# A change to a kernel

A Trainium2 kernel in raw Bass. Each change is traced through the code before it is run; then its result is given, and at the end why.

## The inputs

From the reference program:

~~~python
D_MODEL = 1024
BATCH = 1
SEQ = 256
DEPTH = 2
NORM_EPS = 1e-6
CONV_WIDTH = 4
DN_HEADS = 4
DN_HEAD_DIM = 128
DN_WIDTH = DN_HEADS * DN_HEAD_DIM
DN_CHUNK = 64
MB_HEADS = 4
MB_HEAD_DIM = 128
MB_WIDTH = MB_HEADS * MB_HEAD_DIM
MB_BLOCK = 256
MB_TOP_K = 3
MB_QUERY_BLOCK = 16
MB_SCALE = MB_HEAD_DIM ** -0.5
ROPE_THETA = 500000.0
ROPE_DIMS = MB_HEAD_DIM // 4
LRU_WIDTH = 512
LRU_GROUPS = 8
LRU_GROUP_DIM = LRU_WIDTH // LRU_GROUPS
LRU_C = 8.0
N_BRANCH = 3
FFN_HIDDEN = -(-8 * D_MODEL // (3 * 256)) * 256
IN_SPLIT_WIDTHS = (DN_WIDTH, DN_WIDTH, DN_WIDTH, DN_WIDTH, DN_HEADS, DN_HEADS,
                   MB_WIDTH, MB_WIDTH, MB_WIDTH, LRU_WIDTH, LRU_WIDTH, N_BRANCH * D_MODEL)
IN_COLS = sum(IN_SPLIT_WIDTHS)
kernel_name = 'hybrid_deltanet_moba_rglru_block'
~~~

## The kernel

This version passes the check below. Parts that the changes do not touch are left out, as marked.

~~~python
from contextlib import ExitStack
import numpy as np
import concourse.bass as bass
from concourse import mybir
F32 = mybir.dt.float32
F32R = mybir.dt.float32r
I32 = mybir.dt.int32
ALU = mybir.AluOpType
ACT = mybir.ActivationFunctionType
AX = mybir.AxisListType.X
P = 128
D = 1024
T = 256
L = 2
HEADS = 4
HD = 128
SUB = 64
TAPS = 4
EPS = 1e-6
FFN = 2816
KT = D // P
# ... lines 22 to 30 left out
RING = 5
AHEAD = RING - 1
TQ, TK, TV, TMQ, TMK, TMV, TLX, TLY, TZ, TG = 0, 4, 8, 12, 16, 20, 24, 28, 32, 36
# ... lines 34 to 36 left out
    at = 0
# ... lines 38 to 50 left out
class Signal:
    def __init__(self, sem, name, known):
        self.sem, self.name = sem, name
        self.marks = known.get(name, {})
        self.n, self.new, self.layer = 0, {}, -1
    def up(self, step=None, layer=None):
        self.n += 1
        if step is not None:
            self.mark(step, layer)
        return self.sem, 1
    def mark(self, step, layer=None):
        self.new[self.layer if layer is None else layer, step] = self.n
    def at(self, layer, step):
        return self.sem, self.marks.get((layer, step), 1)
    def last(self, back=0):
        return self.sem, self.n - back
def build(nc, wstream, params, consts, norms, final, x_in, xt_in, ab_in, out, known):
    ctx = ExitStack()
    with ctx:
        def sb(name, shape, dt=F32):
            return ctx.enter_context(nc.sbuf_tensor(name, shape, dt))
        def sem(name):
            return ctx.enter_context(nc.semaphore(name))
# ... lines 74 to 93 left out
        Kend = sb("Kend", [P, HEADS, HD])
        small = sb("small", [P, 300])
        wab = sb("wab", [P, KT, 16], F32R)
        rab = sb("rab", [P, L, KT, 8])
        bank = [ctx.enter_context(nc.psum_tensor(f"bank{i}", [P, 512], F32)) for i in range(8)]
        loaded_raw = [sem(f"loaded_raw{i}") for i in range(RING)]
        loaded_xt = [sem(f"loaded_xt{i}") for i in range(4)]
        loaded_x, loaded_final = sem("loaded_x"), sem("loaded_final")
        loaded_con, loaded_nrm, loaded_par, loaded_ab = (sem(n) for n in ("loaded_con", "loaded_nrm", "loaded_par", "loaded_ab"))
        stored = sem("stored")
# ... lines 104 to 110 stand in the diff
        def p_(name, i=0, n=1, p=slice(0, P)):
# ... lines 112 to 118 stand in the diff
                        ("vsc", 8), ("qe", 8), ("ro", 8), ("n0", 16), ("n1", 16)]:
            sm[name] = small[:, at:at + n]
            at += n
        assert at <= 300
        def tiles(t, n, p=slice(0, P)):
            return proj[p, t:t + n, :]
        def flat(ap):
            return ap.rearrange("p a b -> p (a b)")
        def mat(t):
            return flat(tiles(t, 2)).rearrange("p (g c) -> p g c", g=8)
        def wide(t, n):
            return flat(tiles(t, n)).rearrange("p (g c) -> p g c", c=P)
        def over(ap, n):
            return ap.unsqueeze(1).broadcast_to([ap.shape[0], n, ap.shape[1]])
        def each(ap, n):
            return ap.unsqueeze(2).broadcast_to([ap.shape[0], ap.shape[1], n])
        ROT, AB, E1, NC, N01, CM, XM = 48, 44, 36, 40, 42, 44, 46
        SQJ = 48
        PR, PT, VTOK = 48, 54, 8
        S1, WB, VN0, VN1, O1, OJ, OZ, ZT = 36, 16, 18, 38, 20, 8, 4, 4
        XC, TR, TI, A0, UU, HS = 12, 52, 0, 24, 20, 52
        MIX = 0
        XT, JUNK, FINAL = 52, 44, TZ
        lower, upper = slice(0, 64), slice(64, 128)
        halves = ((0, lower), (1, upper))
        def b3(i, g):
            return bank[i][:, :].rearrange("p (g c) -> p g c", g=g)
# ... lines 146 to 179 left out
        def _(sp):
            def load(m):
                if m >= RING:
                    sp.wait_ge(*DV.at("w", ("lo", m - RING)))
                sp.dma_start(raw_of(m), wstream[m // 2, :, (m % 2) * HALF:(m % 2 + 1) * HALF]).then_inc(loaded_raw[m % RING], 16)
            sp.dma_start(nrm[:, :], norms).then_inc(loaded_nrm, 16)
            for p in range(4):
                sp.dma_start(tiles(XT + 2 * p, 2), xt_in[:, 2 * p:2 * p + 2, :]).then_inc(loaded_xt[p], 16)
                if p < 2:
                    load(p)
            sp.dma_start(rab[:, :, :, :], ab_in).then_inc(loaded_ab, 16)
            load(2)
            load(3)
            sp.dma_start(x[:, :, :], x_in).then_inc(loaded_x, 16)
            load(4)
            sp.dma_start(con[:, :], consts).then_inc(loaded_con, 16)
            for l in range(L):
                if l:
                    sp.wait_ge(*AC.at(l - 1, ("gates", 29)))
                    sp.wait_ge(*DV.at(l - 1, ("mixed", 3)))
                sp.dma_start(par[:, :], params[l]).then_inc(loaded_par, 16)
                for k in range(NH):
                    if l * NH + k + RING < NM:
                        load(l * NH + k + RING)
                    if l == L - 1 and k == 2 * FFN0:
                        sp.wait_ge(*DV.at(l, ("mixed", 3)))
                        sp.dma_start(flat(tiles(FINAL, 4)), final).then_inc(loaded_final, 16)
            for t in range(2):
                for c in range(2):
                    sp.wait_ge(*DV.at(L, ("out", t, c)))
                    sp.dma_start(out[:, t, c * 512:(c + 1) * 512], x[:, t, c * 512:(c + 1) * 512]).then_inc(stored, 16)
            sp.wait_ge(stored, 64)
        @block.tensor
        def _(pe):
# ... lines 214 to 255 left out
            def gate_up(l, k, j, q):
                m = l * NH + k
                for t in range(2):
# ... lines 259 to 262 left out
                    for n in range(2):
                        kt, col = 2 * q + n, slice(n * 512, (n + 1) * 512)
                        if j == 0 and t == 0:
                            pe.wait_ge(*DV.at(l, ("ffn", "lo", kt)))
# ... lines 267 to 318 left out
            def side(l, k):
                if k == 2:
                    pe.wait_ge(loaded_con, 16)
                if k == 1:
                    pe.wait_ge(*DV.at(l, "wab"))
# ... lines 324 to 327 left out
                if k == 3:
                    norm_spread(l, "mix")
                    pe.wait_ge(*DV.at(l, "abrows"))
# ... lines 331 to 337 stand in the diff
                    pe.wait_ge(*DV.at(l, "gcol"))
                    for g in range(8):
                        ins = turn(4, g, sm["gcol"][:, g:g + 1].broadcast_to([P, P]))
                    ins.then_inc(*PE.up("gbc"))
# ... lines 342 to 347 left out
                if k == 13:
                    for g in range(8):
                        h, m = divmod(g, 2)
# ... lines 351 to 378 stand in the diff
                            for a, pa in halves:
# ... lines 380 to 397 stand in the diff
                if k == 26:
                    pe.wait_ge(*DV.at(l, "rope"))
# ... lines 400 to 404 left out
                if k == 28:
                    pe.wait_ge(*DV.at(l, "masked"))
# ... lines 407 to 417 left out
                if k == 32:
                    pe.wait_ge(*AC.at(l, "pcopy"))
                    vt, pt = wide(VTOK, 4), wide(PT, 6)
                    for h in range(HEADS):
                        d0 = bank[2 + h // 2][:, (h % 2) * T:(h % 2) * T + P]
                        d1 = bank[2 + h // 2][:, (h % 2) * T + P:(h % 2 + 1) * T]
                        exact(d0, vt[:, 2 * h, :], pt[:, h, :])
# ... lines 425 to 436 stand in the diff
                    ins.then_inc(*PE.up("state"))
# ... lines 438 to 457 stand in the diff
                    ins.then_inc(*PE.up("o1"))
                if k in (35, 37):
# ... lines 460 to 464 left out
                        pe.wait_ge(*AC.at(l, "tanh_i"))
# ... lines 466 to 472 stand in the diff
                            ins = turn(6, 2 * h + m, wide(OZ, 4)[:, 4 * m + h, :])
# ... lines 474 to 477 left out
            for l in range(L):
# ... lines 479 to 481 left out
                for k in range(NH):
# ... lines 483 to 487 left out
                    elif c < C_IN:
# ... lines 489 to 491 left out
                        if c == 0:
                            aw = lambda kt: pe.wait_ge(*DV.at(l, ("mix", "lo", kt)))
# ... lines 494 to 530 left out
        def _(act):
            def hi(m):
                act.wait_ge(*landed(m))
                if m >= RING:
                    act.wait_ge(*PE.at((m - RING) // NH, ("bulk", (m - RING) % NH)))
                act.copy(whi_of(m), raw_of(m)).then_inc(*AC.up(("hi", m), "w"))
            def x_norm(l, step, nidx):
                first = step == "mix" and l == 0
                for kt in range(KT):
                    if first and kt == 0:
                        act.wait_ge(loaded_nrm, 16)
                    if first and kt in (2, 4):
                        hi(kt // 2 - 1)
                    if kt % 2 == 0:
                        act.wait_ge(*((loaded_xt[kt // 2], 16) if first else PE.at(l, (step, "xT", kt // 2))))
# ... lines 546 to 563 stand in the diff
                if k == 5:
                    act.wait_ge(*DV.at(l, "aabs"))
                    act.activation(sm["e"], sm["vabs"], ACT.Exp, scale=-1.0).then_inc(*AC.up())
                    act.activation(sm["bcol"], sm["bcol"], ACT.Tanh, scale=0.5).then_inc(*AC.up("aexp"))
                if k in CONV_AT:
                    c = CONV_AT.index(k)
# ... lines 570 to 578 stand in the diff
                    act.wait_ge(*PE.at(l, ("kT", "qT")[k - 13]))
                    for g in range(8):
                        act.activation(wide(SQJ, 8)[:, 8 * (k - 13) + g, :], b3(b + g // 4, 4)[:, g % 4, :], ACT.Square,
# ... lines 582 to 591 stand in the diff
                        act.activation(Vb[:, g, :], b3(2 + g // 4, 4)[:, g % 4, :], ACT.Copy, scale=sm["vsc"][:, g:g + 1]).then_inc(*AC.up("vb"))
                if k in (27, 28):
# ... lines 594 to 596 left out
                    for t in (0, 1) if k == 27 else (2, 3):
                        act.activation(proj[:, XC + t, :], proj[:, TLX + t, :], ACT.Identity, bias=p_("convb", t),
                                       scale=p_("conv", TAPS * (12 + t) + 3)).then_inc(*AC.up(("xtap", t // 2)))
                if k + 1 in CONV_AT:
# ... lines 601 to 604 left out
                    for i in range(2):
                        act.activation(tmp[:, c % 2, i * T:(i + 1) * T], proj[:, 2 * c + i, :], ACT.Copy,
                                       scale=p_("conv", TAPS * (2 * c + i) + 3)).then_inc(*AC.up(("tap", c)))
                if k == 28:
                    act.wait_ge(*DV.at(l, "rowmax"))
                    pr = flat(tiles(PR, 6))
                    for g in range(8):
                        a, b = (g * P, g * P + P) if g < 4 else (512 + (g - 4) * T, 512 + (g - 3) * T)
                        act.activation(pr[:, a:b], pr[:, a:b], ACT.Exp, bias=sm["mx"][:, g:g + 1], scale=HD ** -0.5,
                                       accum_out=sm["rs"][:, g:g + 1]).then_inc(*AC.up())
                    AC.mark("exp")
                if k == 29:
                    act.wait_ge(*PE.at(l, "mvT"))
# ... lines 618 to 626 stand in the diff
                if k == 33:
                    act.wait_ge(*PE.at(l, "pv"))
                    for i in range(2):
                        act.copy(flat(bhi[:, 4 + 2 * i:6 + 2 * i, :]), bank[2 + i][:, :]).then_inc(*AC.up())
                    AC.mark("mbhi")
                if k == 36:
# ... lines 633 to 638 stand in the diff
                    w, dst, bias = (("wi", TI, "bih"), ("wr", TR, "brh"))[k - 37]
                    act.wait_ge(*PE.at(l, w))
                    for t in range(4):
# ... lines 642 to 648 stand in the diff
                        for h in range(HEADS):
# ... lines 650 to 680 stand in the diff
                if k % 2 == 0 and 18 <= c <= 29:
                    act.wait_ge(*DV.at(l, ("evac", c)))
                    for i in range(2):
                        t = 2 * c + i
                        act.activation(proj[:, t, :], proj[:, t, :], ACT.Tanh, bias=sm["bgh"][:, t - TG:t - TG + 1],
                                       scale=0.5).then_inc(*AC.up())
                    AC.mark(("gates", c))
                if 66 <= k <= 72 and (k - 66) % 6 == 0:
                    for f in range(2):
                        i = 2 * ((k - 66) // 6) + f
                        act.wait_ge(*DV.at(l, ("mixf", i)))
                        act.activation(ahi[:, 2 * i:2 * i + 2, :], tiles(MIX + 2 * i, 2), ACT.Copy, scale=0.5).then_inc(*AC.up(("mixhi", i)))
                if k == 2 * FFN0:
                    x_norm(l, "ffn", l * 2 + 1)
                for j in range(PAIRS):
                    if k == 2 * FFN0 + ffn_done(j):
                        if j == 0:
                            act.wait_ge(*DV.at(l, "scales"))
                        for t in range(2):
                            act.wait_ge(*PE.at(l, ("gu", j, t)))
                            act.activation(proj[:, TH + 2 * (j % 2) + t, :], gu_bank(j, t)[:, 0:256], ACT.Tanh,
                                           scale=sm["hr"][:, t:t + 1]).then_inc(*AC.up(("ftanh", j, t)))
                    if k == 2 * FFN0 + ffn_turned(j):
                        act.wait_ge(*PE.at(l, ("hT", j)))
                        act.copy(flat(bhi[:, 2 * (j % 2):2 * (j % 2) + 2, :]), bank[3][:, :]).then_inc(*AC.up(("hidhi", j)))
# ... lines 706 to 719 left out
            for t in range(2):
                act.wait_ge(*DV.at(L, ("mix", "x", t, 1)))
                squares("mix", t)
        @block.vector
        def _(dv):
            def step(ins, name=None):
                ins.then_inc(*DV.up(name))
                return DV.n
            def settle(back=0):
                dv.wait_ge(*DV.last(back))
            def lo(m):
                dv.wait_ge(*AC.at("w", ("hi", m)))
                dv.tensor_tensor(wlo_of(m), raw_of(m), whi_of(m), ALU.subtract).then_inc(*DV.up(("lo", m), "w"))
            def rsqrt(l, src, y, n, scale, eps, done):
# ... lines 734 to 737 left out
                for i in range(3):
                    settle()
                    step(dv.scalar_tensor_tensor(out=u, in0=y, scalar=-0.5, in1=y, op0=ALU.mult, op1=ALU.mult))
                    settle()
# ... lines 742 to 747 stand in the diff
                step(dv.reciprocal(acc, s2))
# ... lines 749 to 776 left out
            def x_norm(l, name, nidx):
                for kt in range(KT):
                    if name == "mix" and l == 0 and kt in (2, 4):
                        lo(kt // 2 - 1)
                    if kt % 2 == 0:
                        dv.wait_ge(*AC.at(l, (name, "hi", kt // 2)))
# ... lines 783 to 797 left out
            def evacuate(l, k):
                for c in (0, 1) if k == 4 else (k // 2 - 1,) if k % 2 == 0 and k > 4 and k // 2 <= C_IN else ():
# ... lines 800 to 804 left out
                    step(dv.tensor_tensor(tiles(2 * c, 2), in_bank(c)[:, :].rearrange("p (a b) -> p a b", a=2),
# ... lines 806 to 813 stand in the diff
                    step(dv.tensor_scalar(sm["brh"], p_("br", 0, 4), 0.5, None, ALU.mult))
# ... lines 815 to 834 left out
                if k == 8:
                    dv.wait_ge(*AC.at(l, "aexp"))
                    log1p(l, sm["e"], sm["s"], sm["s2"], sm["acc"])
                    step(dv.tensor_scalar(sm["bcol"], sm["bcol"], 0.5, 0.5, ALU.mult, ALU.add))
# ... lines 839 to 841 left out
                    step(dv.tensor_tensor(sm["g"].rearrange("p (h m) -> p h m", m=2), sm["acc"][:, 4:12].rearrange("p (h m) -> p h m", m=2),
# ... lines 843 to 851 stand in the diff
                    step(dv.scalar_tensor_tensor(out=flat(tiles(2 * c, 2)), in0=tmq[:, :], scalar=1.0, in1=tmp[:, c % 2, :],
                                                 op0=ALU.add, op1=ALU.mult), ("silu", c))
                if k in CONV_AT:
                    c = CONV_AT.index(k)
# ... lines 856 to 869 stand in the diff
                    settle()
# ... lines 871 to 887 stand in the diff
                        gs = slice(4 * b, 4 * b + 4)
                        for a, pa in halves:
                            cs = slice(SUB * a, SUB * a + SUB)
                            step(dv.tensor_tensor(mat(NC)[pa, gs, :], b3(4 + b, 4)[pa, :, cs], wide(E1, 4)[pa, gs, cs], ALU.mult))
                    for b in range(2):
                        gs = slice(4 * b, 4 * b + 4)
# ... lines 894 to 900 left out
                    step(dv.transpose(flat(Tm[:, :, :]), flat(Rm[:, :, :])), ("level", 0))
                if k == 18:
                    dv.wait_ge(*PE.at(l, "qk"))
# ... lines 904 to 915 stand in the diff
                        step(dv.tensor_tensor(Rm[:, :, :], Rm[:, :, :], b3(5, 8), ALU.subtract))
                        settle()
                        step(dv.transpose(flat(Tm[:, :, :]), flat(Rm[:, :, :])), ("level", i + 1))
                    else:
                        dv.wait_ge(*PE.at(l, ("RX", i)))
                        for a, pa in halves:
# ... lines 922 to 938 stand in the diff
                    for h in range(HEADS):
                        step(dv.scalar_tensor_tensor(out=wide(WB, 2)[:, h, :], in0=b3(7, 4)[:, h, :], scalar=sm["n1"][:, h:h + 1],
                                                     in1=Vb[:, 2 * h + 1, :], op0=ALU.mult, op1=ALU.add), "w")
                if k == 36:
                    for t in range(2):
# ... lines 944 to 957 stand in the diff
                    rsqrt(l, sm["sso"], sm["ro"], 8, 1.0, 0.0, None)
# ... lines 959 to 972 stand in the diff
                                                     in1=flat(bhi[:, 2 * i:2 * i + 2, :]).bitcast(F32), op0=ALU.mult, op1=ALU.subtract), "dn_out")
                if k in (18, 21):
                    r, s = (tiles(t + 4 * (k == 21), 4, slice(0, 32)) for t in (TMQ, ROT))
# ... lines 976 to 991 left out
                    step(dv.tensor_tensor(p0, b3(6, 4), over(c_("causal", 128), 4), ALU.add))
# ... lines 993 to 996 left out
                        step(dv.tensor_tensor(p1[:, :, P:T], s1[:, :, P:T], over(c_("causal", 128), 2), ALU.add), "masked")
                if k == 28:
                    pr = flat(tiles(PR, 6))
                    p0 = pr[:, 0:512].rearrange("p (h k) -> p h k", h=4)
                    dv.wait_ge(*DV.at(l, "masked"))
                    step(dv.tensor_reduce(sm["mx"][:, 0:4], p0, AX, ALU.max))
                    step(dv.tensor_reduce(sm["mx"][:, 4:8], pr[:, 512:1536].rearrange("p (h k) -> p h k", h=4), AX, ALU.max))
                    settle()
                    step(dv.tensor_scalar(sm["mx"], sm["mx"], -(HD ** -0.5), None, ALU.mult), "rowmax")
# ... lines 1006 to 1012 left out
                    step(dv.tensor_tensor(p0, p0, each(sm["rs"][:, 0:4], P), ALU.mult))
                    step(dv.tensor_tensor(p1, p1, each(sm["rs"][:, 4:8], T), ALU.mult), "probs")
                if k == 34:
                    dv.wait_ge(*AC.at(l, "mbhi"))
                    for i in range(2):
                        step(dv.tensor_tensor(flat(blo[:, 4 + 2 * i:6 + 2 * i, :]), bank[2 + i][:, :],
                                              flat(bhi[:, 4 + 2 * i:6 + 2 * i, :]), ALU.subtract), "mb_out")
                if k in (31, 32):
                    i = k - 31
# ... lines 1022 to 1061 stand in the diff
                c = k // 2 - 1 - C_IN
                if k % 2 == 0 and 0 <= c < C_Y:
                    hf, br = divmod(c, 3)
# ... lines 1065 to 1067 left out
                    for i in range(2):
                        f = 4 * hf + 2 * i
                        g, mx = flat(tiles(TG + 8 * br + f, 2)), flat(tiles(MIX + f, 2))
# ... lines 1071 to 1073 left out
                    if br:
                        settle()
                        for i in range(2):
                            f = 4 * hf + 2 * i
                            g, mx = flat(tiles(TG + 8 * br + f, 2)), flat(tiles(MIX + f, 2))
# ... lines 1079 to 1088 left out
                for j in range(PAIRS):
# ... lines 1090 to 1097 left out
                    if k == 2 * FFN0 + ffn_turned(j):
                        b = slice(2 * (j % 2), 2 * (j % 2) + 2)
                        dv.wait_ge(*AC.at(l, ("hidhi", j)))
                        step(dv.tensor_tensor(flat(blo[:, b, :]), bank[3][:, :], flat(bhi[:, b, :]).bitcast(F32), ALU.subtract), ("hidden", j))
            HSM = UU
            DV.layer = 0
# ... lines 1104 to 1111 stand in the diff
                    if k in (2, 2 * FFN0 + 2):
                        rnorm(l, "mix" if k == 2 else "ffn")
# ... lines 1114 to 1132 left out
            for t in range(2):
                dv.wait_ge(*AC.at(L, ("mix", "sq", t)))
                rsqrt(L, sm["ss"][:, t:t + 1], sm["nr"][:, t:t + 1], 1, 1.0 / D, EPS, "last_nr")
                settle()
                for c in range(2):
# ... lines 1138 to 1143 stand in the diff
def _constants():
    con = np.zeros((P, NCON), np.float32)
# ... lines 1146 to 1166 left out
def kernel(x, norm_mix, w_in, b_gate, dn_conv, dn_a_log, dn_dt_bias, dn_norm, dn_out, mb_out,
# ... lines 1168 to 1221 left out
    known = {}
    for _ in range(3):
        nc = bacc.Bacc("TRN2", target_bir_lowering=False, num_devices=1)
        args = [nc.dram_tensor(n, a.shape, mybir.dt.from_np(a.dtype), kind="ExternalInput").ap() for n, a in arrays.items()]
        o = nc.dram_tensor("out_dram", (P, 2, D), F32, kind="ExternalOutput").ap()
        known = build(nc, *args, o, known)
# ... lines 1228 to 1230 left out
~~~

## The check

Each version is built for the chip and then run in the instruction-level simulator with its race detector on. The run must end, and the outputs must be finite and agree with the reference within bounds. A version can fail by a data race, a semaphore race, a deadlock, NaN or inf, wrong values, a read of memory that it has not written, or a refusal by the build. The simulator fills memory that was never written with NaN and refuses most reads of bytes that still belong to an earlier tile.

## Change 1, to the kernel above

~~~diff
--- before.py
+++ after.py
@@ -104,7 +104,8 @@
         PE = Signal(sem("tensor_done"), "pe", known)
         DV = Signal(sem("vector_done"), "dv", known)
         AC = Signal(sem("scalar_done"), "ac", known)
-        signals = (PE, DV, AC)
+        PO = Signal(sem("gpsimd_done"), "po", known)
+        signals = (PE, DV, AC, PO)
         block = ctx.enter_context(nc.Block())
         def c_(name, n=None, p=slice(0, P)):
             return con[p, CON[name]:CON[name] + n]
@@ -112,7 +113,7 @@
             return par[p, OFF[name] + i:OFF[name] + i + n]
         sm = {}
         at = 0
-        for name, n in [("gcol", 8), ("bcol", 8), ("egc", 8), ("kes", 4), ("mx", 8), ("rs", 8),
+        for name, n in [("gcol", 8), ("bcol", 8), ("egc", 8), ("gneg", 8), ("mx", 8), ("rs", 8),
                         ("brh", 4), ("bih", 4), ("bgh", 24), ("sp2", 4), ("sp4n", 4), ("nwh", 1), ("anex", 4), ("hr", 2), ("s2r", 2),
                         ("v", 12), ("vabs", 12), ("e", 12), ("s", 12), ("s2", 12), ("acc", 12),
                         ("g", 8), ("ss", 2), ("nr", 2), ("ssk", 8), ("ssq", 8), ("sso", 8), ("kw", 8), ("kb", 8), ("kr", 8),
@@ -331,7 +332,7 @@
                     for m in range(2):
                         ins = exact(bank[3][:, T + 8 * m:T + 8 * m + 8], proj[0:16, AB, m * P:(m + 1) * P], c_("fold", 8, slice(0, 16)))
                     ins.then_inc(*PE.up("abT"))
-                if k == 9:
+                if k == 10:
                     pe.wait_ge(*DV.at(l, "grow"))
                     exact(bank[3][:, 0:8], c_("tri", P), sm["g"]).then_inc(*PE.up("gcum"))
                 if k == 11:
@@ -351,28 +352,28 @@
                         ins = turn(2, g, proj[:, TQ + h, m * P:(m + 1) * P])
                     ins.then_inc(*PE.up("qT"))
                 if k == 15:
-                    pe.wait_ge(*DV.at(l, "dif"))
+                    pe.wait_ge(*AC.at(l, "decays"))
                     for g in range(8):
                         h, m = divmod(g, 2)
                         tok = proj[:, TK + h, m * P:(m + 1) * P]
                         ins = exact(b3(4 + g // 4, 4)[:, g % 4, :], tok, tok)
                     ins.then_inc(*PE.up("kk"))
-                if k == 16:
+                if k == 17:
                     pe.wait_ge(*AC.at(l, "kend"))
                     for g in range(8):
                         h, m = divmod(g, 2)
                         tok = slice(m * P, (m + 1) * P)
                         ins = exact(b3(6 + g // 4, 4)[:, g % 4, :], proj[:, TK + h, tok], proj[:, TQ + h, tok])
                     ins.then_inc(*PE.up("qk"))
-                if k == 17:
+                if k == 18:
                     pe.wait_ge(*AC.at(l, "ssq"))
                     pe.wait_ge(*DV.at(l, ("silu", 5)))
                     for g in range(8):
                         h, m = divmod(g, 2)
                         ins = turn(2, g, proj[:, TV + h, m * P:(m + 1) * P])
                     ins.then_inc(*PE.up("vT"))
-                if 18 <= k <= 27:
-                    i, part = divmod(k - 18, 2)
+                if 19 <= k <= 28:
+                    i, part = divmod(k - 19, 2)
                     if part == 0:
                         pe.wait_ge(*DV.at(l, ("level", i)))
                         for g in range(8):
@@ -380,18 +381,18 @@
                                 ins = exact(b3(4, 8)[pa, g, :], mat(CM)[pa, g, :], Tm[pa, g, :])
                         ins.then_inc(*PE.up(("X", i)))
                     else:
-                        pe.wait_ge(*DV.at(l, ("xcopy", i)))
+                        pe.wait_ge(*AC.at(l, ("xcopy", i)))
                         for g in range(8):
                             for a, pa in halves:
                                 ins = exact(b3(5, 8)[pa, g, :], mat(XM)[pa, g, :], Rm[pa, g, :])
                         ins.then_inc(*PE.up(("RX", i)))
-                if k == 28:
+                if k == 29:
                     pe.wait_ge(*DV.at(l, "blocks"))
                     for g in range(8):
                         ins = exact(b3(4, 8)[upper, g, :], mat(N01)[lower, g, :], Tm[lower, g, :])
                     ins.then_inc(*PE.up("XN"))
-                if k == 29:
-                    pe.wait_ge(*DV.at(l, "xn"))
+                if k == 30:
+                    pe.wait_ge(*AC.at(l, "xn"))
                     for g in range(8):
                         ins = exact(b3(5, 8)[lower, g, :], mat(XM)[upper, g, :], inv[upper, g, SUB:P])
                     ins.then_inc(*PE.up("corner"))
@@ -425,12 +426,12 @@
                         exact(d1, vt[:, 2 * h, :], pt[:, 4 + 2 * h, :], True, False)
                         ins = exact(d1, vt[:, 2 * h + 1, :], pt[:, 5 + 2 * h, :], False, True)
                     ins.then_inc(*PE.up("pv"))
-                if k == 30:
+                if k == 31:
                     pe.wait_ge(*DV.at(l, "inverse"))
                     for h in range(HEADS):
                         ins = exact(b3(7, 4)[:, h, :], inv[:, 2 * h, :], Vb[:, 2 * h, :])
                     ins.then_inc(*PE.up(("vn", 0)))
-                if k == 31:
+                if k == 32:
                     pe.wait_ge(*AC.at(l, ("vn", 0)))
                     for h in range(HEADS):
                         ins = exact(b3(5, 4)[:, h, :], Kend[:, h, :], wide(VN0, 2)[:, h, :])
@@ -438,20 +439,20 @@
                     for h in range(HEADS):
                         ins = exact(b3(4, 4)[:, h, :], attnT[:, 2 * h, :], wide(VN0, 2)[:, h, :])
                     ins.then_inc(*PE.up("o0"))
-                if k == 33:
-                    pe.wait_ge(*DV.at(l, "state"))
+                if k == 34:
+                    pe.wait_ge(*AC.at(l, "state"))
                     for h in range(HEADS):
                         ins = exact(b3(7, 4)[:, h, :], proj[:, TK + h, P:T], wide(S1, 2)[:, h, :])
                     ins.then_inc(*PE.up("ks"))
                     for h in range(HEADS):
                         ins = exact(b3(6, 4)[:, h, :], proj[:, TQ + h, P:T], wide(S1, 2)[:, h, :])
                     ins.then_inc(*PE.up("qs"))
-                if k == 35:
+                if k == 36:
                     pe.wait_ge(*DV.at(l, "w"))
                     for h in range(HEADS):
                         ins = exact(b3(7, 4)[:, h, :], inv[:, 2 * h + 1, :], wide(WB, 2)[:, h, :])
                     ins.then_inc(*PE.up(("vn", 1)))
-                if k == 36:
+                if k == 37:
                     pe.wait_ge(*AC.at(l, ("vn", 1)))
                     for h in range(HEADS):
                         ins = exact(b3(5, 4)[:, h, :], attnT[:, 2 * h + 1, :], wide(VN1, 2)[:, h, :])
@@ -466,7 +467,7 @@
                     for t in range(4):
                         ins = exact(bank[2 + t // 2][:, (t % 2) * T:(t % 2 + 1) * T], p_(w, t * P, P), proj[:, XC + t, :])
                     ins.then_inc(*PE.up(w))
-                if k == 41:
+                if k == 42:
                     pe.wait_ge(*DV.at(l, "gated"))
                     for h in range(HEADS):
                         for m in range(2):
@@ -546,18 +547,22 @@
                     act.activation(ahi[:, kt, :], proj[:, XT + kt, :] if first else xt_of(kt), ACT.Copy,
                                    scale=nrm[:, nidx * KT + kt:nidx * KT + kt + 1]).then_inc(*AC.up((step, "hi", kt // 2)))
                 if first:
-                    for m in range(2, AHEAD):
-                        hi(m)
+                    hi(2)
+                    hi(3)
+                    wab_hi(l)
                     act.wait_ge(loaded_x, 16)
                 for t in range(2):
                     squares(step, t)
+            def wab_hi(l):
+                if l == 0:
+                    act.wait_ge(loaded_ab, 16)
+                act.copy(wab[:, :, 0:8], rab[:, l, :, :]).then_inc(*AC.up("wabh"))
             def squares(step, t):
                 act.activation(flat(tiles(JUNK + 4 * t, 4)), x[:, t, :], ACT.Square,
                                accum_out=sm["ss"][:, t:t + 1]).then_inc(*AC.up((step, "sq", t)))
             def side(l, k):
-                if k == 0:
-                    act.wait_ge(loaded_ab, 16)
-                    act.copy(wab[:, :, 0:8], rab[:, l, :, :]).then_inc(*AC.up("wabh"))
+                if k == 0 and l:
+                    wab_hi(l)
                 if k == 3:
                     act.wait_ge(loaded_par, l * 16 + 16)
                     act.activation(sm["anex"], p_("alog", 0, 4), ACT.Exp).then_inc(*AC.up("anex"))
@@ -570,9 +575,9 @@
                     act.wait_ge(*DV.at(l, ("conv", c)))
                     act.activation(tmq[:, :], tmp[:, c % 2, :], ACT.Tanh, scale=0.5).then_inc(*AC.up(("tanh", c)))
                 if k == 12:
-                    act.wait_ge(*DV.at(l, "dif"))
-                    act.activation(wide(E1, 4), wide(E1, 4), ACT.Exp).then_inc(*AC.up())
-                    act.activation(sm["kes"], sm["kes"], ACT.Exp).then_inc(*AC.up())
+                    act.wait_ge(*PE.at(l, "gbc"))
+                    for g in range(8):
+                        act.activation(wide(E1, 4)[:, g, :], b3(4 + g // 4, 4)[:, g % 4, :], ACT.Exp, bias=sm["gneg"][:, g:g + 1]).then_inc(*AC.up())
                     act.activation(sm["egc"], sm["gcol"], ACT.Exp).then_inc(*AC.up("decays"))
                 if k in (13, 14):
                     name, b = (("ssk", 6), ("ssq", 2))[k - 13]
@@ -582,10 +587,19 @@
                                        accum_out=sm[name][:, g:g + 1]).then_inc(*AC.up())
                     AC.mark(name)
                 if k == 16:
-                    act.wait_ge(*DV.at(l, "kes"))
+                    act.wait_ge(*DV.at(l, "decay"))
                     for h in range(HEADS):
-                        act.activation(Kend[:, h, :], b3(6 + h // 2, 4)[:, 2 * h % 4, :], ACT.Copy, scale=sm["kes"][:, h:h + 1]).then_inc(*AC.up("kend"))
-                if k == 18:
+                        act.activation(Kend[:, h, :], b3(6 + h // 2, 4)[:, 2 * h % 4, :], ACT.Copy, scale=wide(E1, 4)[:, 2 * h, P - 1:P]).then_inc(*AC.up("kend"))
+                if 20 <= k <= 29 and k % 2 == 0:
+                    act.wait_ge(*PE.at(l, ("X", (k - 20) // 2)))
+                    act.copy(mat(XM), b3(4, 8)).then_inc(*AC.up(("xcopy", (k - 20) // 2)))
+                if k == 30:
+                    act.wait_ge(*PE.at(l, "XN"))
+                    act.copy(mat(XM)[upper, :, :], b3(4, 8)[upper, :, :]).then_inc(*AC.up("xn"))
+                if k == 33:
+                    act.wait_ge(*PE.at(l, "state"))
+                    act.copy(flat(tiles(S1, 2)), bank[5][:, :]).then_inc(*AC.up("state"))
+                if k == 19:
                     act.wait_ge(*PE.at(l, "vT"))
                     act.wait_ge(*DV.at(l, "vsc"))
                     for g in range(8):
@@ -618,9 +632,10 @@
                     for i in range(2):
                         act.copy(flat(tiles(VTOK + 2 * i, 2)), bank[2 + i][:, :]).then_inc(*AC.up())
                     AC.mark("vtok")
-                if k == 31:
+                if k == 32:
                     act.wait_ge(*PE.at(l, ("vn", 0)))
                     act.copy(flat(tiles(VN0, 2)), bank[7][:, :]).then_inc(*AC.up(("vn", 0)))
+                if k == 31:
                     act.wait_ge(*PE.at(l, "pT"))
                     for i in range(3):
                         act.copy(flat(tiles(PT + 2 * i, 2)), bank[(2, 3, 6)[i]][:, :]).then_inc(*AC.up("pcopy"))
@@ -633,6 +648,7 @@
                     for t in range(2):
                         act.wait_ge(*PE.at(l, ("z", t)))
                         act.activation(flat(tiles(ZT + 2 * t, 2)), bank[t][:, :], ACT.Tanh, scale=sm["hr"][:, t:t + 1]).then_inc(*AC.up(("tz", t)))
+                if k == 37:
                     act.wait_ge(*PE.at(l, ("vn", 1)))
                     act.copy(flat(tiles(VN1, 2)), bank[7][:, :]).then_inc(*AC.up(("vn", 1)))
                 if k in (37, 38):
@@ -642,7 +658,7 @@
                         act.activation(proj[:, dst + t, :], bank[2 + t // 2][:, (t % 2) * T:(t % 2 + 1) * T], ACT.Tanh,
                                        bias=sm[bias][:, t:t + 1], scale=0.5).then_inc(*AC.up())
                     AC.mark(("tanh_i", "tanh_r")[k - 37])
-                if k == 38:
+                if k == 39:
                     for m in range(2):
                         if m:
                             act.wait_ge(*DV.at(l, "o1"))
@@ -650,31 +666,31 @@
                             act.activation(wide(OJ, 4)[:, 4 * m + h, :], wide(O1, 2)[:, h, :] if m else b3(4, 4)[:, h, :], ACT.Square,
                                            accum_out=sm["sso"][:, 2 * h + m:2 * h + m + 1]).then_inc(*AC.up())
                     AC.mark("osq")
-                if k == 39:
+                if k == 40:
                     act.wait_ge(*AC.last())
                     for t in range(4):
                         act.activation(proj[:, A0 + t, :], proj[:, TR + t, :], ACT.Exp,
                                        bias=sm["sp4n"][:, t:t + 1], scale=sm["sp4n"][:, t:t + 1]).then_inc(*AC.up())
-                if k == 40:
+                if k == 41:
                     act.wait_ge(*AC.last())
                     for t in range(4):
                         act.activation(proj[:, TR + t, :], proj[:, TR + t, :], ACT.Tanh,
                                        bias=sm["sp2"][:, t:t + 1], scale=sm["sp2"][:, t:t + 1]).then_inc(*AC.up())
                     AC.mark("a0")
-                if k == 42:
+                if k == 43:
                     act.wait_ge(*PE.at(l, "oT"))
                     for i in range(2):
                         act.activation(flat(bhi[:, 2 * i:2 * i + 2, :]), bank[6 + i][:, :], ACT.Copy, scale=sm["nwh"]).then_inc(*AC.up(("dnhi", i)))
-                if k == 43:
+                if k == 44:
                     act.wait_ge(*DV.at(l, "lru_m"))
                     act.activation(tiles(TR, 4), tiles(TR, 4), ACT.Sqrt).then_inc(*AC.up("sqT"))
-                if k == 46:
+                if k == 47:
                     act.wait_ge(*DV.at(l, "lru_uv"))
                     act.activation(tiles(TI, 4), tiles(TLY, 4), ACT.Square).then_inc(*AC.up("y2"))
-                if k == 48:
+                if k == 49:
                     act.wait_ge(*DV.at(l, "gelu_in"))
                     act.activation(tiles(TI, 4), tiles(TI, 4), ACT.Tanh, scale=float(np.sqrt(2 / np.pi))).then_inc(*AC.up("gelu_t"))
-                if k == 51:
+                if k == 52:
                     act.wait_ge(*DV.at(l, "lru_f"))
                     act.activation(bhi[:, 8:12, :], tiles(TI, 4), ACT.Copy, scale=0.25).then_inc(*AC.up("lruhi"))
                 c = (k - 2) // 2
@@ -742,6 +758,9 @@
                     step(dv.tensor_tensor(u, u, w, ALU.mult))
                     settle()
                     step(dv.scalar_tensor_tensor(out=y, in0=u, scalar=1.5, in1=y, op0=ALU.add, op1=ALU.mult), done if i == 2 else None)
+            def wab_lo(l):
+                dv.wait_ge(*AC.at(l, "wabh"))
+                step(dv.tensor_tensor(wab[:, :, 8:16], rab[:, l, :, :], wab[:, :, 0:8], ALU.subtract), "wab")
             def log1p(l, e, s, s2, acc):
                 step(dv.tensor_scalar(s2, e, 2.0, None, ALU.add))
                 settle()
@@ -806,8 +825,8 @@
                                           over(rstd[:, :], 2), ALU.mult), ("evac", c))
             def side(l, k):
                 if k == 0:
-                    dv.wait_ge(*AC.at(l, "wabh"))
-                    step(dv.tensor_tensor(wab[:, :, 8:16], rab[:, l, :, :], wab[:, :, 0:8], ALU.subtract), "wab")
+                    if l:
+                        wab_lo(l)
                 if k == 3:
                     dv.wait_ge(loaded_par, l * 16 + 16)
                     step(dv.tensor_scalar(sm["v"][:, 0:4], p_("lam", 0, 4), -1.0, None, ALU.mult))
@@ -843,9 +862,10 @@
                                           each(sm["anex"], 2), ALU.mult), "grow")
                     step(dv.tensor_scalar(sm["sp2"], sm["acc"][:, 0:4], 2.0, None, ALU.mult))
                     step(dv.tensor_scalar(sm["sp4n"], sm["acc"][:, 0:4], -4.0, None, ALU.mult))
-                if k == 10:
+                if k == 11:
                     dv.wait_ge(*PE.at(l, "gcum"))
-                    step(dv.tensor_copy(sm["gcol"], bank[3][:, 0:8]), "gcol")
+                    step(dv.tensor_copy(sm["gcol"], bank[3][:, 0:8]))
+                    step(dv.tensor_scalar(sm["gneg"], bank[3][:, 0:8], -1.0, None, ALU.mult), "gcol")
                 if k - 1 in CONV_AT:
                     c = CONV_AT.index(k - 1)
                     dv.wait_ge(*AC.at(l, ("tanh", c)))
@@ -856,14 +876,6 @@
                     dv.wait_ge(*AC.at(l, ("tap", c)))
                     conv(l, [proj[:, 2 * c + i, :] for i in range(2)], [tmp[:, c % 2, i * T:(i + 1) * T] for i in range(2)],
                          [OFF["conv"] + TAPS * (2 * c + i) for i in range(2)], ("conv", c))
-                if k == 12:
-                    dv.wait_ge(*PE.at(l, "gbc"))
-                    for b in range(2):
-                        gs = slice(4 * b, 4 * b + 4)
-                        step(dv.tensor_tensor(wide(E1, 4)[:, gs, :], b3(4 + b, 4), each(sm["gcol"][:, gs], P), ALU.subtract))
-                        step(dv.tensor_tensor(sm["kes"][:, 2 * b:2 * b + 2], b3(4 + b, 4)[:, 0:4:2, P - 1], sm["gcol"][:, 4 * b:4 * b + 4:2], ALU.subtract))
-                    settle()
-                    step(dv.tensor_scalar(wide(E1, 4), wide(E1, 4), 0.0, None, ALU.min), "dif")
                 if k == 14:
                     dv.wait_ge(*AC.at(l, "ssk"))
                     step(dv.tensor_scalar(sm["kw"], sm["ssk"], 4 * EPS, None, ALU.add))
@@ -871,17 +883,14 @@
                     step(dv.reciprocal(sm["kb"], sm["kw"]))
                     settle()
                     step(dv.tensor_tensor(sm["kb"], sm["kb"], sm["bcol"], ALU.mult))
-                    dv.wait_ge(*AC.at(l, "decays"))
-                    settle()
-                    step(dv.tensor_tensor(sm["kes"], sm["kes"], sm["kb"][:, 0:8:2], ALU.mult), "kes")
-                    for g in range(8):
-                        step(dv.scalar_tensor_tensor(out=wide(E1, 4)[:, g, :], in0=wide(E1, 4)[:, g, :], scalar=sm["kb"][:, g:g + 1],
-                                                     in1=c_("tri", P), op0=ALU.mult, op1=ALU.mult), "decay")
+                    settle()
+                    dv.wait_ge(*PO.at(l, "masked"))
+                    step(dv.tensor_tensor(wide(E1, 4), wide(E1, 4), each(sm["kb"], P), ALU.mult), "decay")
                 if k == 15:
                     rsqrt(l, sm["ssk"], sm["kr"], 8, 1.0, 4 * EPS, None)
                     settle()
                     step(dv.scalar_tensor_tensor(out=sm["vsc"], in0=sm["kw"], scalar=0.5, in1=sm["kr"], op0=ALU.mult, op1=ALU.mult), "vsc")
-                if k == 16:
+                if k == 17:
                     dv.wait_ge(*PE.at(l, "kk"))
                     dv.wait_ge(*DV.at(l, "decay"))
                     for b in range(2):
@@ -904,12 +913,11 @@
                     for b in range(2):
                         gs = slice(4 * b, 4 * b + 4)
                         step(dv.tensor_tensor(attnT[:, gs, :], b3(6 + b, 4), wide(E1, 4)[:, gs, :], ALU.mult), "attn")
-                if 19 <= k <= 28:
-                    i, part = divmod(k - 19, 2)
+                if 20 <= k <= 29:
+                    i, part = divmod(k - 20, 2)
                     if part == 0:
-                        dv.wait_ge(*PE.at(l, ("X", i)))
-                        step(dv.tensor_copy(mat(XM), b3(4, 8)), ("xcopy", i))
                         if i < 4:
+                            dv.wait_ge(*PE.at(l, ("X", i)))
                             step(dv.tensor_tensor(mat(CM), mat(NC), over(c_(("up4", "up8", "up16", "up32")[i], SUB), 8), ALU.mult))
                     elif i < 4:
                         dv.wait_ge(*PE.at(l, ("RX", i)))
@@ -922,17 +930,12 @@
                             step(dv.tensor_tensor(inv[pa, :, SUB * a:SUB * a + SUB], Rm[pa, :, :], b3(5, 8)[pa, :, :], ALU.subtract))
                         settle(1)
                         step(dv.transpose(Tm[32:64, :, 0:32], inv[0:32, :, 32:64]), "blocks")
-                if k == 29:
-                    dv.wait_ge(*PE.at(l, "XN"))
-                    step(dv.tensor_copy(mat(XM)[upper, :, :], b3(4, 8)[upper, :, :]), "xn")
+                if k == 30:
                     step(dv.tensor_scalar(sm["qe"], sm["ssq"], EPS * HD, 4 * EPS * EPS * HD, ALU.mult, ALU.add))
-                if k == 30:
+                if k == 31:
                     dv.wait_ge(*PE.at(l, "corner"))
                     step(dv.tensor_scalar(inv[lower, :, SUB:P], b3(5, 8)[lower, :, :], -1.0, None, ALU.mult), "inverse")
-                if k == 32:
-                    dv.wait_ge(*PE.at(l, "state"))
-                    step(dv.tensor_copy(flat(tiles(S1, 2)), bank[5][:, :]), "state")
-                if k == 34:
+                if k == 35:
                     dv.wait_ge(*PE.at(l, "ks"))
                     step(dv.tensor_scalar(sm["n1"][:, 0:4], sm["egc"][:, 1:8:2], -1.0, None, ALU.mult))
                     settle()
@@ -944,14 +947,14 @@
                         dv.wait_ge(*AC.at(l, ("tz", t)))
                         step(dv.scalar_tensor_tensor(out=flat(tiles(TZ + 2 * t, 2)), in0=flat(tiles(ZT + 2 * t, 2)), scalar=1.0,
                                                      in1=bank[t][:, :], op0=ALU.add, op1=ALU.mult), ("zs", t))
-                if k == 37:
+                if k == 38:
                     dv.wait_ge(*PE.at(l, "qs"))
                     for h in range(HEADS):
                         step(dv.tensor_scalar(wide(O1, 2)[:, h, :], b3(6, 4)[:, h, :], sm["egc"][:, 2 * h + 1:2 * h + 2], None, ALU.mult))
                     dv.wait_ge(*PE.at(l, "o1"))
                     settle()
                     step(dv.tensor_tensor(flat(tiles(O1, 2)), flat(tiles(O1, 2)), bank[5][:, :], ALU.add), "o1")
-                if k == 39:
+                if k == 40:
                     dv.wait_ge(*AC.at(l, "osq"))
                     step(dv.scalar_tensor_tensor(out=sm["sso"], in0=sm["sso"], scalar=1.0 / HD, in1=sm["qe"], op0=ALU.mult, op1=ALU.add))
                     settle()
@@ -959,14 +962,14 @@
                     settle()
                     step(dv.tensor_tensor(sm["ro"].rearrange("p (h m) -> p h m", m=2), sm["ro"].rearrange("p (h m) -> p h m", m=2),
                                           over(sm["nr"], 4), ALU.mult))
-                if k == 40:
+                if k == 41:
                     settle()
                     for m in range(2):
                         for h in range(HEADS):
                             step(dv.scalar_tensor_tensor(out=wide(OZ, 4)[:, 4 * m + h, :], in0=wide(O1, 2)[:, h, :] if m else b3(4, 4)[:, h, :],
                                                          scalar=sm["ro"][:, 2 * h + m:2 * h + m + 1], in1=wide(TZ, 4)[:, 4 * m + h, :],
                                                          op0=ALU.mult, op1=ALU.mult), "gated")
-                if k == 43:
+                if k == 44:
                     for i in range(2):
                         dv.wait_ge(*AC.at(l, ("dnhi", i)))
                         step(dv.scalar_tensor_tensor(out=flat(blo[:, 2 * i:2 * i + 2, :]), in0=bank[6 + i][:, :], scalar=sm["nwh"],
@@ -1022,40 +1025,40 @@
                     dv.wait_ge(*AC.at(l, ("xtap", i)))
                     conv(l, [proj[:, TLX + t, :] for t in (2 * i, 2 * i + 1)], [proj[:, XC + t, :] for t in (2 * i, 2 * i + 1)],
                          [OFF["conv"] + TAPS * (12 + t) for t in (2 * i, 2 * i + 1)], "xc")
-                if k == 38:
+                if k == 39:
                     dv.wait_ge(*AC.at(l, "tanh_i"))
                     step(dv.scalar_tensor_tensor(out=tiles(TI, 4), in0=tiles(TI, 4), scalar=1.0, in1=tiles(XC, 4),
                                                  op0=ALU.add, op1=ALU.mult))
-                if k == 42:
+                if k == 43:
                     dv.wait_ge(*AC.at(l, "a0"))
                     settle()
                     step(dv.scalar_tensor_tensor(out=tiles(HSM, 4), in0=tiles(A0, 4), scalar=1.0,
                                                  in1=tiles(TR, 4), op0=ALU.add, op1=ALU.mult), "lru_m")
                     settle()
                     step(dv.tensor_scalar(tiles(A0, 4), tiles(HSM, 4), -1.0, 1.0, ALU.mult, ALU.add))
-                if k == 44:
+                if k == 45:
                     dv.wait_ge(*AC.at(l, "sqT"))
                     settle()
                     step(dv.scalar_tensor_tensor(out=tiles(HSM, 4), in0=tiles(A0, 4), scalar=1.0, in1=tiles(TR, 4),
                                                  op0=ALU.add, op1=ALU.mult))
                     settle()
                     step(dv.tensor_tensor(tiles(HSM, 4), tiles(HSM, 4), tiles(TI, 4), ALU.mult), "lru_uv")
-                if k == 45:
+                if k == 46:
                     dv.wait_ge(*DV.at(l, "lru_uv"))
                     for t in range(4):
                         step(dv.tensor_tensor_scan(proj[:, HS + t, :], proj[:, A0 + t, :], proj[:, HSM + t, :], 0.0, ALU.mult, ALU.add))
-                if k == 47:
+                if k == 48:
                     dv.wait_ge(*AC.at(l, "y2"))
                     step(dv.tensor_scalar(tiles(TI, 4), tiles(TI, 4), 0.044715, 1.0, ALU.mult, ALU.add))
                     settle()
                     step(dv.tensor_tensor(tiles(TI, 4), tiles(TI, 4), tiles(TLY, 4), ALU.mult), "gelu_in")
-                if k == 49:
+                if k == 50:
                     dv.wait_ge(*AC.at(l, "gelu_t"))
                     step(dv.scalar_tensor_tensor(out=tiles(TI, 4), in0=tiles(TI, 4), scalar=1.0, in1=tiles(TLY, 4),
                                                  op0=ALU.add, op1=ALU.mult))
                     settle()
                     step(dv.tensor_tensor(tiles(TI, 4), tiles(TI, 4), tiles(HS, 4), ALU.mult), "lru_f")
-                if k == 51:
+                if k == 53:
                     dv.wait_ge(*AC.at(l, "lruhi"))
                     step(dv.scalar_tensor_tensor(out=blo[:, 8:12, :], in0=tiles(TI, 4), scalar=0.25, in1=bhi[:, 8:12, :].bitcast(F32),
                                                  op0=ALU.mult, op1=ALU.subtract), "lru_out")
@@ -1104,8 +1107,9 @@
             step(dv.memset(tmp[:, 0, :], 0.0), "zeros")
             step(dv.memset(inv[upper, :, 0:SUB], 0.0))
             x_norm(0, "mix", 0)
-            for m in range(2, AHEAD):
-                lo(m)
+            lo(2)
+            lo(3)
+            wab_lo(0)
             for l in range(L):
                 DV.layer = l
                 for k in range(NH):
@@ -1138,6 +1142,12 @@
                     cols = slice(c * 512, (c + 1) * 512)
                     step(dv.scalar_tensor_tensor(out=x[:, t, cols], in0=x[:, t, cols], scalar=sm["nr"][:, t:t + 1],
                                                  in1=flat(tiles(FINAL, 4))[:, cols], op0=ALU.mult, op1=ALU.mult), ("out", t, c))
+        @block.gpsimd
+        def _(po):
+            for l in range(L):
+                PO.layer = l
+                po.wait_ge(*AC.at(l, "decays"))
+                po.affine_select(wide(E1, 4), wide(E1, 4), [[0, 8], [1, P]], ALU.is_ge, 0.0, base=0, channel_multiplier=-1).then_inc(*PO.up("masked"))
         return {s.name: s.new for s in signals}
 def _columns(w):
     return np.concatenate([w[:, :, 0:1536], w[:, :, 2056:4616], w[:, :, 1536:2048], w[:, :, 4616:]], axis=2)
~~~

### Trace

1. The hunks in order.
 - A new `PO` signal joins `signals`.
 - `kes` (4 columns) is replaced by `gneg` (8).
 - PE: `gcum` moves 9→10. `kk` waits on AC "decays". `qk`, `vT`, the X/RX ladder, `XN`, `corner`, `vn`, `state`, `ks/qs`, `o1` and `oT` move by one or stay. Waits on "xcopy", "xn" and "state" turn from DV to AC.
 - ACT: `wab_hi` runs early for layer 0. E1 = Exp(bank 4/5 + `gneg`). Kend is scaled by E1's last column. ACT makes the copies to XM and S1. `vn` and the LRU steps move.
 - DV: `wab_lo` runs early and `gneg` is written. "dif" and "kes" are removed, "decay" becomes one multiply, and the ladder and tail shift by one (`lru_out` goes 51→53).
 - GpSimd: one `affine_select` per layer on E1 (tiles 36..39).

2. Space in `small`: the first row is 6×8 = 48, the second 49, the six 12s 72, then 60, then 56. That is 285 of 300, so the assert holds.

3. Does `PO` resolve? `known.get("po", {})` is empty on the first of three builds; later builds read `s.new`. `PO.layer = l` and `PO.up("masked")` give (0,"masked")=1 and (1,"masked")=2. DV's `PO.at(l, "masked")` therefore waits for 1 and then 2. One engine alone increments this semaphore. DV's own "masked" is a separate dictionary.

4. Is the new mask the old one? `tri` was the lhsT of a cumulative sum, so it is one at column c >= row p. The select keeps 0*g + c - p >= 0, which is the same set. Column 127 is kept for every p, so `wide(E1, 4)[:, 2 * h, P - 1:P]` after "decay" is exp(gc[127]-gc[p])*kb for g=2h. The old `kes` used `b3(4 + b, 4)[:, 0:4:2, P - 1]` minus `gcol` and `kb[:, 0:8:2]`: the same four values.

5. What of the dropped clamp `0.0, None, ALU.min`? Below the diagonal the exponent is now positive. A strong decay over 128 tokens could exceed fp32's exponent range and give inf. The old multiply by `tri` would have turned inf into NaN; the select replaces those elements by 0.0 before DV multiplies. So final values stay finite if the select discards them. Whether a transient inf arises rests on input sizes that are not printed. This stays open as a risk.

6. E1 ordering: ACT writes after `PE.at(l, "gbc")`, and PE gbc waits on DV "gcol", incremented by the `gneg` write, so the bias is ready. Readers of the previous layer's tiles 36..39 on DV precede gcol. Then `po.wait_ge(*AC.at(l, "decays"))` covers all eight Exps, since ACT is FIFO and "decays" is the ninth increment. DV waits on PO, and ACT's Kend and DV's NC wait on "decay". The chain is closed. GpSimd touches SBUF only, so its lack of a PSUM port is respected.

7. Banks 4/5: gbc is now read by ACT, and `kk` waits on "decays" before overwriting. `egc` reaches DV through decays→PO→DV. Bank 3: the two `gcol` and `gneg` reads both precede the mark that PE waits on at k=11.

8. Ladder, first trip: PE 19 waits on level 0 (DV 17) and writes bank 4. ACT 20 waits on X0 and copies XM. PE 20 waits on AC xcopy 0 and writes bank 5. DV 20 waits on X0 and rewrites CM, which X0 had finished reading. DV 21 waits on RX0 and gives level 1, awaited by PE 21.
 Middle, i=2: PE 23, ACT 24, PE 24, DV 25, the same pattern.
 Last, i=4: PE 27, ACT 28, PE 28, DV 29 "blocks". DV 28 has no work because of `if i < 4`.
 XM reuse: ACT's next copy waits on X(i+1), which PE completes after RX(i). Bank 4 reuse: PE passed the xcopy wait before the next X.

9. Could ACT 28 deadlock? The xcopy stands before the "rowmax" wait in `side`. PE 28 waits on xcopy before its later "masked" wait, so PE does not need anything behind rowmax there.

10. Tail of the inverse: PE 29 XN after blocks, ACT 30 copies the upper half, PE 30 corner waits on AC "xn", DV 31 "inverse", PE 31 vn0. ACT 31 pcopy, ACT 32 vn0. PE 32 first waits on pcopy and does pv, then waits on vn0 and does state and o0. ACT 33 waits on state, whose bank 5 write follows DV's corner read by way of "inverse". No wait points backwards.

11. S1 is tiles 36/37, evacuated again by DV at k=38 for c=18. PE reads S1 at 34, and the chunk's matmuls come at 36/37. MATMULs complete in program order, so a wait on that chunk would cover `qs`; the evacuation's wait itself is left out. VN1 (38/39): read by PE at 37, evacuated at 40, by the same argument.

12. ZT (tiles 4..7) is written by ACT 36 after "z"; PE `ks` reads TK there at 34. The z posting lines are left out. The columns are chunks 16/17, k=32..35, so the final product falls at 35, after side 34. TI (tiles 0..3) is written by ACT 37 after "wi" of PE 35, behind `qs` at 34.

13. Banks 6/7 in the tail: qs overwrites bank 6 after pcopy, which PE awaited at 32. vn1 overwrites bank 7 after DV "w". oT at 42 follows "gated" (DV 41), itself after DV's bank 6 read. The vn1 copy is behind o1.

14. LRU chain: ACT 39 osq, DV 40; ACT 41 a0, DV 43 lru_m, ACT 44, DV 45, DV 46 scan, ACT 47, DV 48, ACT 49, DV 50, ACT 52, DV 53. Each wait names an earlier step. HS (52..55) is read at 50, and its evacuation falls at 54. HSM (20..23) is written at 43, after ACT's squares of O1 and DV's own reads at 41.

15. `wab`: SP issues `rab` before `load(2)`. ACT does hi(2), hi(3), wab_hi. DV's `wab_lo(0)` waits on "wabh" with `DV.layer = 0` set, so PE's "wab" wait at k=1 finds its mark. Layer 1 keeps the old place through `if l`.

16. Removed names: "dif", "kes" and DV's "xcopy", "xn" and "state" have no printed reader left. Vb moved to ACT 19, before xcopy 0 on ACT, which PE awaits at 20, so later writes to banks 2/3 are ordered after it.

17. Weighing: no race or cycle was found. The riskiest access is the unclamped E1, closed by `dv.wait_ge(*PO.at(l, "masked"))` and the select's fill. The residue is an inf on the way, and the builder's view of the `affine_select` arguments, on which the Trainium skill does not say. The forecast is a pass.

Verdict before the run: it passes the check (chance of passing: 77 in 100).

### Result

The version produced NaN or inf.

~~~text
NonfiniteError: dt.float32@bank4_set:[[512, 128], [1, 128]]_acted has 5683 nonfinite elements, 34.686279296875%
~~~

## Trying a fix

Step 5 left this open: in `bank4_set`, 5683 of one 128 by 128 block's 16384 activation results overflowed, fewer than the 8128 below the diagonal. The select comes too late. The exponent must be clamped before `ACT.Exp`; ScalarE's Relu can do that, leaving VectorE relieved.

~~~diff
--- before.py
+++ after.py
@@ -114,5 +114,5 @@
         sm = {}
         at = 0
-        for name, n in [("gcol", 8), ("bcol", 8), ("egc", 8), ("gneg", 8), ("mx", 8), ("rs", 8),
+        for name, n in [("gcol", 8), ("bcol", 8), ("egc", 8), ("mx", 8), ("rs", 8),
                         ("brh", 4), ("bih", 4), ("bgh", 24), ("sp2", 4), ("sp4n", 4), ("nwh", 1), ("anex", 4), ("hr", 2), ("s2r", 2),
                         ("v", 12), ("vabs", 12), ("e", 12), ("s", 12), ("s2", 12), ("acc", 12),
@@ -578,5 +578,7 @@
                     act.wait_ge(*PE.at(l, "gbc"))
                     for g in range(8):
-                        act.activation(wide(E1, 4)[:, g, :], b3(4 + g // 4, 4)[:, g % 4, :], ACT.Exp, bias=sm["gneg"][:, g:g + 1]).then_inc(*AC.up())
+                        act.activation(wide(E1, 4)[:, g, :], b3(4 + g // 4, 4)[:, g % 4, :], ACT.Relu, bias=sm["gcol"][:, g:g + 1], scale=-1.0).then_inc(*AC.up())
+                    act.wait_ge(*AC.last())
+                    act.activation(wide(E1, 4), wide(E1, 4), ACT.Exp, scale=-1.0).then_inc(*AC.up())
                     act.activation(sm["egc"], sm["gcol"], ACT.Exp).then_inc(*AC.up("decays"))
                 if k in (13, 14):
@@ -865,6 +867,5 @@
                 if k == 11:
                     dv.wait_ge(*PE.at(l, "gcum"))
-                    step(dv.tensor_copy(sm["gcol"], bank[3][:, 0:8]))
-                    step(dv.tensor_scalar(sm["gneg"], bank[3][:, 0:8], -1.0, None, ALU.mult), "gcol")
+                    step(dv.tensor_copy(sm["gcol"], bank[3][:, 0:8]), "gcol")
                 if k - 1 in CONV_AT:
                     c = CONV_AT.index(k - 1)
~~~

Relu of `gcol` minus the bank value is never negative, so Exp with scale -1.0 gets min(difference, 0), the old clamp, and stays at most one. `AC.last()` orders Exp after all eight Relus, and "decays" still follows Exp. Dropping `gneg` takes `small` from 285 to 277 columns. The added risks are Relu itself and a fault that the overflow hid, such as the select's arguments or the moved steps; a pass remains likely. Chance of passing: 84 in 100.

The patched version passed the check.

The run confirms that a clamp before Exp cures the fault, and that the select's arguments and the moved steps pass in the simulator; the patched version was not run on a chip. No run tested the removal of `gneg` alone. The patch gives up the single ScalarE pass over E1: a second pass and a wait for the Relus are added. VectorE stays relieved of the difference and the clamp. No other printed place needs mending.

## Why change 1 failed

The rule, from the stated check and the message, is that an activation's own result must be finite, not only what later readers see. Before the change, `0.0, None, ALU.min` ran on E1 before Exp and bounded the half that `tri` later zeroed.

On a chip the fill with 0.0 would probably discard the infs before any reader, since it selects and does not multiply. This was not run.

The trace in hindsight. Step 5 found the place, then answered a different question, whether final values stay finite, although the check counts NaN or inf on the way. It left the magnitude open as resting on inputs not printed.

The inputs are indeed not printed. But 127 steps pass 88.7, about where an fp32 exponential overflows, at a mean decay of only about 0.7 per token, and softplus at zero is already 0.69 before the `anex` factor. The old clamp guarded exactly this half of the square. That should have outweighed an open question.

Step 17 was false in saying that `dv.wait_ge(*PO.at(l, "masked"))` and the fill close the unclamped E1: they order and clean what later readers see, but act after Exp has written its result. It named "an inf on the way" as the residue and still forecast a pass, which was false. Its finding of no race and no cycle was not contradicted: the patched version, which keeps the moved steps, passed.

The last sentence of step 13 is wrong if "behind o1" means after it: `pe.wait_ge(*AC.at(l, ("vn", 1)))` puts the copy before o1. That order also keeps the copy ahead of oT's write to bank 7, so nothing fails by it.

To carry over. When a change drops a clamp before an exponential and masks its result instead, bound the exponent over the masked half too: the check objects to an inf on the way even if a later select discards it.
